# A change to a kernel

A Trainium2 kernel in raw Bass. Each change is traced through the code before it is run; then its result is given, and at the end why.

## The inputs

From the reference program:

~~~python
D_MODEL = 1024
BATCH = 1
SEQ = 512
DEPTH = 1
DEC_BATCH = 8
DEC_SEQ = 8
PAST_LEN = 2048
PAGE_SIZE = 128
CONV_DIM = 512
CONV_WIDTH = 31
N_HEADS = 8
QK_NOPE = 64
QK_ROPE = 32
QK_HEAD = QK_NOPE + QK_ROPE
V_HEAD = 64
Q_LORA = 384
KV_LORA = 256
ROPE_BASE = 10000.0
SCALE = QK_HEAD ** -0.5
Q_BLOCK = 128
D_FF = 2816
EPS = 1e-6
IN_SPLITS = (2 * CONV_DIM,
             2 * CONV_DIM + Q_LORA,
             2 * CONV_DIM + Q_LORA + KV_LORA,
             2 * CONV_DIM + Q_LORA + KV_LORA + QK_ROPE,
             2 * CONV_DIM + Q_LORA + KV_LORA + QK_ROPE + D_MODEL)
IN_COLS = 2 * CONV_DIM + Q_LORA + KV_LORA + QK_ROPE + 2 * D_MODEL
kernel_name = 'macaron_conv_mla_gated_hybrid_step'
~~~

The reference program's inputs, by name, type and shape:

~~~text
x_prompt: float32 [1, 512, 1024]
x_sample: float32 [8, 8, 1024]
cache_ckv: float32 [1, 160, 128, 256]
cache_kpe: float32 [1, 160, 128, 32]
state_conv: float32 [1, 8, 30, 512]
page_table: int32 [8, 16]
norm_ffn1: float32 [1, 1024]
ffn1_w_gu: float32 [1, 1024, 5632]
ffn1_w_down: float32 [1, 2816, 1024]
norm_mix: float32 [1, 1024]
w_in: float32 [1, 1024, 3744]
conv_w: float32 [1, 31, 512]
conv_b: float32 [1, 512]
conv_ln_g: float32 [1, 512]
conv_ln_b: float32 [1, 512]
w_conv_out: float32 [1, 512, 1024]
q_a_norm: float32 [1, 384]
w_uq: float32 [1, 384, 768]
kv_a_norm: float32 [1, 256]
w_uk: float32 [1, 256, 8, 64]
w_uv: float32 [1, 256, 8, 64]
q_head_norm: float32 [1, 96]
k_head_norm: float32 [1, 96]
w_attn_out: float32 [1, 512, 1024]
w_out: float32 [1, 1024, 1024]
norm_ffn2: float32 [1, 1024]
ffn2_w_gu: float32 [1, 1024, 5632]
ffn2_w_down: float32 [1, 2816, 1024]
~~~

## The kernel

This version passes the check below. Parts that the changes do not touch are left out, as marked.

~~~python
from contextlib import ExitStack
import numpy as np
import concourse.bass as bass
from concourse import mybir
F32 = mybir.dt.float32
F32R = mybir.dt.float32r
I32 = mybir.dt.int32
ALU = mybir.AluOpType
ACT = mybir.ActivationFunctionType
AX = mybir.AxisListType.X
ds = bass.ds
P = 128
D = 1024
KD = D // P
TP, NS, DS_ = 512, 8, 8
TS = NS * DS_
T = TP + TS
HALF = T // 2
PT_TILES = TP // P
NT = PT_TILES + 1
DFF = 2816
FT = DFF // P
DK = FT // 2
C = 512
CT = C // P
W = 31
PRE = W - 1
H, DN, DR, DV = 8, 64, 32, 64
DH = DN + DR
QL, KL = 384, 256
LAT = QL + KL + DR
LATC = -(-LAT // P)
PAST, PAGE = 2048, 128
NP = PAST // PAGE
SCALE = float(DH) ** -0.5
EPS = 1e-6
MASKED = -1e30
EXT_S = PRE + TP
SEG = PRE + DS_
EXT = EXT_S + NS * SEG
HQ = H * DS_
RAWS, HIS = 4, 2
G_FFN1, G_MIX, G_FFN2, G_CB, G_LG, G_LB, G_QA = 0, 8, 16, 24, 28, 32, 36
NG = G_QA + QL // P
CONVW = NG
NCOL = NG + CT * W
# ... lines 47 to 59 left out
def layer(nc, x_prompt, x_sample, cache_ckv, cache_kpe, state_conv, page_table, w, const, out):
    ctx = ExitStack()
    with ctx:
        lo_end = nc.sbuf_base
        cursor = [-(-lo_end // 64) * 64]
        def here(nbytes):
            at = cursor[0]
            cursor[0] += -(-nbytes // 32) * 32
            return at
        def place(name, shape, dt, at):
            return nc.alloc_sbuf_tensor_at(name, shape, dt, offset=at)
# ... lines 71 to 73 left out
            return ctx.enter_context(nc.semaphore(name))
        xT = keep("xT", [P, KD, T], F32)
# ... lines 76 to 81 stand in the diff
        causal = keep("causal", [P, P], F32)
        rope = keep("rope", [P, 2, NT, DR // 2], F32)
        cols = keep("cols", [P, NCOL], F32)
        rstd_at = cursor[0]
        rstd = keep("rstd", [P, T], F32)
        sumsq_at = cursor[0]
        sumsq = keep("sumsq", [P, T], F32)
        sq = keep("sq", [P, 2, T], F32)
        ta = keep("ta", [P, T], F32)
        tb_at = cursor[0]
        tb = keep("tb", [P, T], F32)
        kvg_at = cursor[0]
        kvg = keep("kvg", [P, KL], F32)
        gqk = keep("gqk", [P, DH], F32)
        A0 = cursor[0]
        room = nc.sbuf_usable_end - A0
        XB = 4 * KD * T
# ... lines 99 to 107 left out
        gates = place("gates", [P, 2 * KD, T], F32, S1)
        y = place("y", [P, CT, T], F32, S1 + 2 * XB)
        S2 = S1 + 2 * XB + 4 * CT * T
        ext = place("ext", [P, CT, EXT], F32, S2)
# ... lines 112 to 117 left out
        W_AT = S3 + 8192
        state_rows = place("state_rows", [NS // 2 * PRE, 2, C], F32, W_AT)
        u_rows = place("u_rows", [TS, 2, C], F32, W_AT + 8 * C)
        u_new = place("u_new", [P, CT, TS], F32, W_AT + 16 * C)
        w_uq = place("w_uq", [P, QL // P, H * DH], F32, W_AT)
        o_nat = place("o_nat", [P, NT, H * DV], F32, W_AT)
        assert W_AT + 4 * NT * H * DV <= nc.sbuf_usable_end, nc.sbuf_usable_end - W_AT
        q_nat = place("q_nat", [P, NT, H, DH], F32, A0)
# ... lines 126 to 135 stand in the diff
        kT = place("kT", [DH, TP], F32, S2 + 24704)
        den_inv = place("den_inv", [P, PT_TILES], F32, S2 + 27264)
        gk = place("gk", [P, DH], F32, S2 + 26880)
        prob = place("prob", [P, PT_TILES, TP], F32, LAT_AT)
        probT = place("probT", [P, 10, P], F32, LAT_AT + 8192)
        lat_ss = place("lat_ss", [P, 2, NT], F32, S2 + 26752)
        small = place("small", [P, 3, PT_TILES], F32, S2 + 26816)
        q_new = place("q_new", [TS, H, DH], F32, A0)
        rope_rep = place("rope_rep", [TS, H, 4, DR], F32, A0 + 3072)
# ... lines 145 to 153 stand in the diff
        uk_lo = place("uk_lo", [P, KL // P, H * DN], F32R, S2 + 34944)
        q_hi = place("q_hi", [P, 2, KL // P, HQ], F32R, A0 + 33504)
        q_lo = place("q_lo", [P, 2, KL // P, HQ], F32R, A0 + 34528)
        c_nat = place("c_nat", [P, 2, NP, KL], F32, A0)
        diag = place("diag", [HQ, HQ], F32, A0 + 32896)
        kpe_ss = place("kpe_ss", [P, NP], F32, A0 + 33152)
        top = place("top", [HQ, 1], F32, A0 + 33216)
        mx = place("mx", [P, HQ], F32, A0 + 33248)
        kpe_nat = place("kpe_nat", [P, 2, NP, DR], F32, S3)
        kpeT = place("kpeT", [P, 2, P], F32, rstd_at)
# ... lines 164 to 172 stand in the diff
        oT_lo = place("oT_lo", [P, CT, T], F32R, S2 + XB // 2)
        y_hi = place("y_hi", [P, CT, T], F32R, S2 + XB)
        y_lo = place("y_lo", [P, CT, T], F32R, S2 + XB + XB // 2)
        assert S2 + 2 * XB <= S3
# ... lines 177 to 183 left out
        ps = ctx.enter_context(nc.psum_tensor("ps", [P, 8, 512], F32))
        def unit(s):
            return ps[:, 2 * s:2 * s + 2, 0:HALF]
        def halves(ap):
            return ap.rearrange("p (h n) -> p h n", h=2)
# ... lines 189 to 191 left out
        w_in_sem = [sem(f"w_arrived{r}") for r in range(RAWS)]
        w_hi_done, w_lo_done, w_used = sem("w_hi_done"), sem("w_lo_done"), sem("w_used")
        tr_done = sem("tr_done")
        unit_read = sem("unit_read")
# ... lines 196 to 201 left out
        glu_sig, gate_sig = sem("glu_sig"), sem("gate_sig")
        conv_p_step, conv_s_step = sem("conv_p_step"), sem("conv_s_step")
        small_in, uq_in, late_in = sem("small_in"), sem("uq_in"), sem("late_in")
        filled = sem("filled")
# ... lines 206 to 211 left out
        ln_sum, ln_centred, ln_sq, ln_sumsq, ln_inv, ln_root, ln_done, ln_mm = (sem(n) for n in (
            "ln_sum", "ln_centred", "ln_sq", "ln_sumsq", "ln_inv", "ln_root", "ln_done", "ln_mm"))
        masked, maxed, den_done = sem("masked"), sem("maxed"), sem("den_done")
        prep_q, prep_tr, prep_copied, prep_mm, prep_lat, ready_new, uk_split, loop_free = (sem(n) for n in (
# ... lines 216 to 219 left out
        page_mm, page_sq, page_red = (sem(n) for n in ("page_mm", "page_sq", "page_red"))
        pe_tr, pe_copied, scores_read = (sem(n) for n in ("pe_tr", "pe_copied", "scores_read"))
# ... lines 222 to 226 left out
        o_new_mm, oT_tr, oT_h, yh_done, yl_done, mh_done, ml_done, m_sum = (sem(n) for n in (
# ... lines 228 to 230 left out
        rows_done = sem("rows_done")
# ... lines 232 to 240 left out
        n_gate = n_lat + LATC
        n_merge = n_gate + 2 * KD
# ... lines 243 to 250 left out
        q_gate = q_urows + 1
# ... lines 252 to 254 left out
        q_mean = q_qkv + 2 * NT
        q_var = q_mean + 1
# ... lines 257 to 261 left out
        def load_chunk(sp, n, r, src, k0, k1, col, width, wait=True):
# ... lines 263 to 270 left out
        def split_hi(act, n, r, size, free=True):
            act.wait_ge(w_in_sem[r], arrived(n, r))
            if free:
                act.wait_ge(w_used, n - (HIS - 1))
            act.activation(w_hibuf[:, r % HIS, 0:size], w_rawbuf[:, r, 0:size], ACT.Copy).then_inc(w_hi_done, 1)
        def split_lo(pool, n, r, size):
            pool.wait_ge(w_hi_done, n + 1)
            pool.tensor_tensor(w_lobuf[:, r, 0:size], w_rawbuf[:, r, 0:size],
                               w_hibuf[:, r % HIS, 0:size].bitcast(F32), ALU.subtract).then_inc(w_lo_done, 1)
        def product(pe, r, s, kts, hi, lo, width=P, w0=0, first=True, last=True, wait_k=None):
            for i, k in enumerate(kts):
# ... lines 282 to 286 left out
                for j, (a, b) in enumerate(((wh, hi), (wh, lo), (wl, hi))):
                    for h in range(2):
                        mm = pe.matmul(ps[0:width, 2 * s + h, 0:HALF], a, b[:, k, h * HALF:(h + 1) * HALF],
# ... lines 290 to 303 left out
        def _(sp):
# ... lines 305 to 339 left out
            for c in range(LATC):
                n = n_lat + c
                load_chunk(sp, n, n % RAWS, wi, 0, KD, 2 * C + c * P, min(P, LAT - c * P))
            sp.dma_start(w_uk[:, :, :], w["w_uk"][0].rearrange("(k p) h d -> p k (h d)", p=P)).then_inc(small_in, 16)
            sp.dma_start(w_uv[:, :, :], w["w_uv"][0].rearrange("(k p) h d -> p k (h d)", p=P)).then_inc(small_in, 16)
# ... lines 345 to 351 stand in the diff
            for s in range(NS):
                sp.dma_start(out["conv_s"][0, s, PRE - DS_:PRE, :], u_rows[s * DS_:(s + 1) * DS_, 1, :]).then_inc(stored, 16)
            sp.dma_start(out["conv_s"][0, :, 0:PRE - DS_, :], state_conv[0, :, DS_:PRE, :]).then_inc(stored, 16)
            sp.wait_ge(stored, 160)
            sp.dma_start(w_uq[:, :, :], w["w_uq"][0].rearrange("(k p) c -> p k c", p=P)).then_inc(uq_in, 16)
# ... lines 357 to 361 left out
            lc = lat[:, 0:PT_TILES, QL:QL + KL]
            sp.dma_start(out["ckv_p"][0, 0].rearrange("(i p) c -> p i c", p=P), lc).then_inc(stored, 16)
# ... lines 364 to 370 stand in the diff
            sp.wait_ge(uk_split, 1)
            def load_pages(s, b, used=None):
                for g in range(NP // 4):
                    if used is not None:
                        sp.wait_ge(pages_used, used + (g + 1))
                    for k in range(4):
                        t = 4 * g + k
                        page = sp.value_load(pages[0:1, ds(s * NP + t, 1)], min_val=0, max_val=cache_ckv.shape[1] - 1)
                        sp.dma_start(c_nat[:, b, t, :], cache_ckv[0, ds(page, 1), :, :].rearrange("a p c -> (a p) c")).then_inc(page_in[b][g], 16)
                        sp.dma_start(kpe_nat[:, b, t, :], cache_kpe[0, ds(page, 1), :, :].rearrange("a p c -> (a p) c")).then_inc(page_in[b][g], 16)
            load_pages(0, 0)
            load_pages(1, 1)
# ... lines 383 to 389 stand in the diff
                for c in range(4):
                    load_chunk(sp, i * 4 + (n_wout + c), (n_wout + c) % RAWS, wt, 0, KD, i * (4 * P) + c * P, P)
            wv2, wd2 = wview("ffn2_w_gu"), wview("ffn2_w_down")
            with sp.Fori(0, FT // 2) as i:
# ... lines 394 to 405 left out
        def _(pool):
            pool.memset(ones[:, :], 1.0).then_inc(ones_done, 1)
# ... lines 408 to 416 left out
            for c in range(LATC):
                split_lo(pool, n_lat + c, (n_lat + c) % RAWS, KD * min(P, LAT - c * P))
            pool.wait_ge(w_lo_done, n_gate)
            pool.memset(lat[TS:P, PT_TILES, :], 0.0).then_inc(filled, 1)
# ... lines 421 to 428 stand in the diff
                ins.then_inc(pool_step, 1)
                pool.wait_ge(pool_step, steps[0])
            pool.wait_ge(unit_read, q_rows + NT)
# ... lines 432 to 443 stand in the diff
                if n < P:
# ... lines 445 to 453 stand in the diff
                n = P if i < PT_TILES else TS
# ... lines 455 to 457 left out
                pool.tensor_tensor(q_nat[0:n, i], q_nat[0:n, i], gqk[0:n, None, :].broadcast_to([n, H, DH]), ALU.mult)\
                    .then_inc(q_gained, 1)
# ... lines 460 to 469 stand in the diff
            def squares(s, b, uses, prev, nxt):
# ... lines 471 to 473 left out
                    pool.wait_ge(kpe_red, s)
# ... lines 475 to 481 stand in the diff
                lo4(i * 4 + n_wout, n_wout, KD * P)
            with pool.Fori(0, FT // 2) as i:
                lo4(i * 4 + n_ffn2_up, n_ffn2_up, KD * P)
            with pool.Fori(0, KD // 2) as i:
                lo4(i * 4 + n_ffn2_down, n_ffn2_down, DK * P)
        @block.scalar
        def _(act):
# ... lines 489 to 496 left out
            act.dma_start(kvg[:, :], w["kv_a_norm"][0:1, :].broadcast_to([P, KL])).then_inc(const_in, 16)
            act.dma_start(gqk[:, :], w["q_head_norm"][0:1, :].broadcast_to([P, DH])).then_inc(const_in, 16)
            def x_parts(v, t, c, gain, x_hi=x_hi):
# ... lines 500 to 503 left out
                act.activation(sq[:, c % 2:c % 2 + 1, :], tile, ACT.Square).then_inc(sq_done, 1)
                act.activation(x_hi[:, ds(t, 1), :], tile, ACT.Copy, scale=cols[:, ds(t + gain, 1)]).then_inc(xh_done, 1)
# ... lines 506 to 558 left out
            def gate(g):
                act.wait_ge(unit_read, g + (q_gate + 1))
                act.activation(gates[:, ds(g, 1), :], gates[:, ds(g, 1), :], ACT.Sigmoid).then_inc(gate_sig, 1)
# ... lines 562 to 567 left out
                    gate(i * 4 + c)
            for g in range(2 * KD - 4, 2 * KD):
# ... lines 570 to 577 stand in the diff
                ins.then_inc(act_step, 1)
                act.wait_ge(act_step, steps[0])
            act.wait_ge(filled, 2)
# ... lines 581 to 588 left out
            act.activation(lat_ss[:, :, :], lat_ss[:, :, :], ACT.Sqrt).then_inc(lat_root, 1)
# ... lines 590 to 629 left out
            with act.Fori(1, H - 1) as h:
                q_copy(h + 1)
# ... lines 632 to 644 stand in the diff
            def queries_hi(s, b):
                act.activation(q_hi[:, b].rearrange("p k (h q) -> p (k h) q", q=DS_), queries(s), ACT.Copy).then_inc(q_hi_done, 1)
# ... lines 647 to 651 left out
            def soft_act(r, b):
                act.wait_ge(kinv_done, r + 1)
                act.activation(k_inv[:, :, :], k_inv[:, :, :], ACT.Sqrt).then_inc(kroot_done, 1)
                act.activation(s_buf[0:TS, b, NP, :].rearrange("p (h q) -> p h q", q=DS_),
                               s_new[:, :, ds(r, 1), :].rearrange("p h s q -> p h (s q)"), ACT.Copy).then_inc(new_copied, 1)
                yield
                act.wait_ge(shifted, r + 1)
                act.activation(s_buf[:, b, 0:NP, :], s_buf[:, b, 0:NP, :], ACT.Exp, scale=SCALE)
                act.activation(s_buf[0:TS, b, NP, :], s_buf[0:TS, b, NP, :], ACT.Exp, scale=SCALE).then_inc(p_done, 1)
                yield
# ... lines 662 to 664 left out
            def act_seq(s, b, uses, prev, nxt):
                soft = soft_act(s - 1, 1 - b) if prev else None
                for pp in range(NP // 2):
# ... lines 668 to 676 left out
                    for u in range(2):
                        t = 2 * pp + u
                        act.wait_ge(page_mm, s * NP + (t + 1))
                        if not (isinstance(s, int) and s == 0 and t < 2):
                            act.wait_ge(page_red, s * NP + (t - 1))
                        act.activation(sq[:, u, 0:H * DN], ps[:, k_bank(b, t), :], ACT.Square).then_inc(page_sq, 1)
                    if prev and pp in (0, 3):
                        next(soft)
            pages_hi(0, 0)
            kpe_copy(0, 0)
            sequences(act, act_seq)
            for _ in soft_act(NS - 1, 1):
                pass
            def y_silu(c):
                act.wait_ge(ln_done, c + 1)
# ... lines 692 to 697 stand in the diff
            for c in range(CT):
                act.activation(y_hi[:, c, :], y[:, c, :], ACT.Copy).then_inc(yh_done, 1)
            for c in range(CT):
                s = (q_o + c) % 4
                act.wait_ge(oT_tr, c + 1)
                act.activation(oT_hi[:, c, 0:TP], ps[:, 2 * s, :], ACT.Copy)
# ... lines 704 to 709 stand in the diff
                act.activation(m_hi[:, t, :], ta[:, :], ACT.Copy).then_inc(mh_done, 1)
            for t in range(KD):
                if t < KD - 1:
                    next_hi(n_wout + t + 2)
# ... lines 714 to 720 left out
        def _(pe):
# ... lines 722 to 746 left out
            def sums(v):
                pe.wait_ge(acc_done, KD * (v + 1))
                pe.wait_ge(ones_done, 1)
                for b in range(3):
                    mm = pe.matmul(stat[:, b, :], ones[:, :], sumsq[:, b * (T // 3):(b + 1) * (T // 3)], start=True, stop=True)
# ... lines 752 to 824 left out
            for i in range(NT):
                n = P if i < PT_TILES else TS
                q = q_qkv + 2 * i
                s = q % 4
# ... lines 829 to 835 stand in the diff
                pe.wait_ge(unit_read, q - 2)
                for b, wt in enumerate((w_uk, w_uv)[0:1 if i == PT_TILES else 2]):
# ... lines 838 to 850 stand in the diff
                    pe.wait_ge(o_done, h - 1)
# ... lines 852 to 862 left out
            def values(h):
# ... lines 864 to 874 left out
                pe.wait_ge(probT_done, h * 3 + 3)
# ... lines 876 to 882 stand in the diff
            with pe.Fori(1, H - 1) as h:
                scores(h + 1)
# ... lines 885 to 893 stand in the diff
                tr = pe.transpose(ps[:, 1, h * TS:(h + 1) * TS], rope_rep[:, h, :, :].rearrange("p r d -> p (r d)"), ident[0:TS, 0:TS])
            tr.then_inc(prep_tr, 1)
            pe.wait_ge(probT_done, 3 * H)
            for h in range(H):
                for k in range(2):
# ... lines 899 to 905 stand in the diff
            for k in range(2):
                for h in range(H):
                    mm = pe.matmul(ps[:, 3 * k, h * TS:(h + 1) * TS], w_ukT[:, h, k * P:(k + 1) * P], qT_new[:, h, :], start=True, stop=True)
            mm.then_inc(prep_mm, 1)
# ... lines 910 to 915 left out
            def transpose_pair(s, b, uses, pp):
                n = s * (NP // 2) + pp
                if pp % 2 == 0:
                    pe.wait_ge(page_in[b][pp // 2], uses * 128)
# ... lines 920 to 926 left out
            def soft_pe(r, b):
                pe.wait_ge(const_in, 13 * 16)
                pe.wait_ge(max_done, r + 1)
                pe.transpose(ps[0:HQ, 7, 0:P], mx[:, :], ident[:, :]).then_inc(max_tr, 1)
                yield
                pe.wait_ge(diag_done, r + 1)
                pe.matmul(ps[:, 7, 0:HQ], ones[0:HQ, :], diag[:, :], start=True, stop=True).then_inc(max_mm, 1)
                yield
                pe.wait_ge(p_done, r + 1)
                for t in range(NP):
                    for k in range(KL // P):
                        mm = pe.matmul(ps[:, 7, k * HQ:(k + 1) * HQ], c_nat[:, b, t, k * P:(k + 1) * P], s_buf[:, b, t, :], start=t == 0 and k == 0, stop=False)
                    if t % 4 == 3:
                        mm.then_inc(pages_used, 1)
                for k in range(KL // P):
                    pe.matmul(ps[:, 7, k * HQ:(k + 1) * HQ], c_new[:, k * P:(k + 1) * P], s_buf[0:TS, b, NP, :], start=False, stop=False)
                pe.wait_ge(p_summed, r + 1)
                pe.matmul(ps[:, 7, 2 * HQ:3 * HQ], ones[:, :], den_sum[:, :], start=False, stop=False)
                pe.matmul(ps[:, 7, 2 * HQ:3 * HQ], ones[0:TS, :], s_buf[0:TS, b, NP, :], start=False, stop=True).then_inc(lat_mm, 1)
                yield
# ... lines 947 to 951 left out
            def pe_seq(s, b, uses, prev, nxt):
                soft = soft_pe(s - 1, 1 - b) if prev else None
                for pp in range(NP // 2):
# ... lines 955 to 970 left out
                    for u in range(2):
                        t = 2 * pp + u
                        if u == 0:
                            pe.wait_ge(ct_lo, s * (NP // 2) + (pp + 1))
                        if t == 0:
                            pe.wait_ge(q_split, s + 1)
                        if not (isinstance(s, int) and s == 0 and t < 3):
                            pe.wait_ge(page_sq, s * NP + (t - (1 if b == 0 and t < 2 else 2)))
                        for k in range(2):
                            c = (2 * u + k) * P
                            hi, lo = cT_hi[:, pp % 2, c:c + P], cT_lo[:, pp % 2, c:c + P]
                            for j, (a, m, q) in enumerate(((hi, uk_hi, q_hi), (hi, uk_lo, q_lo), (lo, uk_hi, q_hi))):
                                pe.matmul(ps[:, bank, (t % 4) * HQ:(t % 4 + 1) * HQ], a, q[:, b, k, :], start=False, stop=t % 4 == 3 and k == 1 and j == 2)
                                mm = pe.matmul(ps[:, k_bank(b, t), :], a, m[:, k, :], start=k == 0 and j == 0, stop=k == 1 and j == 2)
                        mm.then_inc(page_mm, 1)
            pe.wait_ge(ready_new, 1)
            pe.wait_ge(loop_free, 1)
# ... lines 988 to 995 stand in the diff
                    mm = pe.matmul(ps[0:TS, 6, h * DV:(h + 1) * DV], q_lat[:, k, h].rearrange("p s q -> p (s q)"), w_uv[:, k, h * DV:(h + 1) * DV],
                                   start=k == 0, stop=k == 1)
            mm.then_inc(o_new_mm, 1)
# ... lines 999 to 1006 left out
            for t in range(KD):
                n = n_merge + t
                pe.wait_ge(w_lo_done, n + 1)
                for g, (a, b) in enumerate(((y_hi, y_lo), (oT_hi, oT_lo))):
# ... lines 1011 to 1014 left out
                    mm = product(pe, n % RAWS, q % 4, range(CT), a, b, w0=g * CT)
                mm.then_inc(w_used, 1)
# ... lines 1017 to 1031 left out
        def _(dve):
# ... lines 1033 to 1060 left out
            def scaled(dst, s, rows=P):
                return dve.tensor_tensor(halves(dst), unit(s)[0:rows], halves(rstd[0:rows, :]), ALU.mult)
# ... lines 1063 to 1100 left out
            for j in range(CT):
# ... lines 1102 to 1104 left out
                dve.wait_ge(w_used, n_glu + 2 * j + 1)
                scaled(ta[:, :], s).then_inc(unit_read, 1)
                dve.wait_ge(w_used, n_glu + 2 * j + 2)
                scaled(tb[:, :], (s + 1) % 4).then_inc(unit_read, 1)
# ... lines 1109 to 1111 left out
                dve.tensor_tensor(hist[:, j, :, PRE:SEG], ta[:, TP:T].rearrange("p (s t) -> p s t", t=DS_),
                                  tb[:, TP:T].rearrange("p (s t) -> p s t", t=DS_), ALU.mult).then_inc(ext_done, 1)
            for c in range(LATC):
                rows = min(P, LAT - c * P)
                dve.wait_ge(w_used, n_lat + c + 1)
                scaled(latT[0:rows, c, :], (q_latent + c) % 4, rows).then_inc(unit_read, 1)
            dve.wait_ge(tr_done, KD + 3)
# ... lines 1119 to 1146 stand in the diff
                ins.then_inc(dve_step, 1)
                dve.wait_ge(dve_step, steps[0])
# ... lines 1149 to 1154 left out
            dve.wait_ge(filled, 3)
# ... lines 1156 to 1158 left out
            dve.reciprocal(lat_ss[:, :, :], lat_ss[:, :, :]).then_inc(lat_inv, 1)
# ... lines 1160 to 1172 left out
            for i in range(NT):
# ... lines 1174 to 1176 left out
                dve.scalar_tensor_tensor(c, c, lat_ss[0:n, 1, i:i + 1], kvg[0:n, :], op0=ALU.mult, op1=ALU.mult).then_inc(lat_norm, 1)
            dve.wait_ge(lat_norm, NT)
            dve.tensor_copy(c_new[:, 0:KL], lat[0:TS, PT_TILES, QL:QL + KL])
            for i in range(NT):
                n = P if i < PT_TILES else TS
# ... lines 1182 to 1188 stand in the diff
                n = P if i < PT_TILES else TS
                s = (q_qkv + 2 * i) % 4
                dve.wait_ge(rows_done, 2 * i + 1)
                dve.tensor_copy(q_nat[0:n, i].rearrange("p (b h) d -> p b (h d)", b=2), ps[0:n, 2 * s:2 * s + 2, 0:QL]).then_inc(unit_read, 1)
# ... lines 1193 to 1198 left out
                dve.wait_ge(rows_done, 2 * i + 2)
# ... lines 1200 to 1203 left out
                for m in range(2):
                    for b in range(2):
                        dve.wait_ge(head_sq, 4 * i + 2 * m + b + 1)
                        dve.tensor_reduce(head_ss[0:n, m, i, 4 * b:4 * b + 4], sq[0:n, b, 0:4 * DH].rearrange("p (h d) -> p h d", d=DH), AX, ALU.add)\
                            .then_inc(head_red, 1)
# ... lines 1209 to 1216 stand in the diff
                    ins = dve.tensor_tensor(dst[:, :, :], src[:, 0:PT_TILES, ds(h, 1), :].rearrange("p i h d -> p i (h d)"), inv, ALU.mult)
# ... lines 1218 to 1223 left out
            def maxima(h):
                for i in range(PT_TILES):
                    dve.wait_ge(score_done, h * PT_TILES + (i + 1))
                    blk = ps[:, 2 + i, i * P:(i + 1) * P]
                    dve.tensor_tensor(blk, blk, causal[:, :], ALU.add).then_inc(masked, 1)
# ... lines 1229 to 1232 left out
                dve.tensor_scalar(small[:, 1, :], small[:, 0, :], -SCALE, None, ALU.mult).then_inc(bias_done, 1)
            def inverse_sums(h):
# ... lines 1235 to 1237 left out
                dve.reciprocal(den_inv[:, :], small[:, 2, :]).then_inc(den_done, 1)
            def outputs(h):
# ... lines 1240 to 1242 left out
                src = ps[:, 0, 0:PT_TILES * DV].rearrange("p (i d) -> p i d", d=DV)
                dve.tensor_tensor(dst, src, den_inv[:, :, None].broadcast_to([P, PT_TILES, DV]), ALU.mult).then_inc(o_done, 1)
# ... lines 1245 to 1258 left out
            with dve.Fori(1, H - 2) as h:
                step(h)
                stage(h + 2)
# ... lines 1262 to 1277 stand in the diff
            dve.wait_ge(prep_tr, 1)
            dve.tensor_copy(qT_new[:, :, :].rearrange("p h t -> p (h t)"), ps[0:DN, 0, :]).then_inc(prep_copied, 1)
            dve.wait_ge(filled, 4)
# ... lines 1281 to 1288 left out
            dve.tensor_tensor(uk_lo[:, :, :], w_uk[:, :, :], uk_hi[:, :, :].bitcast(F32), ALU.subtract).then_inc(uk_split, 1)
            dve.wait_ge(prep_mm, 1)
            dve.tensor_copy(q_lat[:, 0].rearrange("p h s q -> p (h s q)"), ps[:, 0, :])
            dve.tensor_copy(q_lat[:, 1].rearrange("p h s q -> p (h s q)"), ps[:, 3, :]).then_inc(prep_lat, 1)
            def queries_lo(s, b):
# ... lines 1294 to 1296 left out
                dve.tensor_tensor(dst, queries(s), hi.bitcast(F32), ALU.subtract).then_inc(q_split, 1)
# ... lines 1298 to 1309 left out
            def soft_dve(r, b):
                def own(ins, k):
                    ins.then_inc(soft_step, 1)
                    dve.wait_ge(soft_step, r * SOFT + k)
                dve.wait_ge(kpe_sq, r + 1)
                dve.tensor_reduce(kpe_ss[:, :], ta[:, 0:NP * DR].rearrange("p (t d) -> p t d", d=DR), AX, ALU.add).then_inc(kpe_red, 1)
                dve.wait_ge(kpe_red, r + 1)
                dve.wait_ge(page_red, (r + 1) * NP)
                own(dve.tensor_tensor(k_inv[:, :, :], page_ss[:, :, :], kpe_ss[:, :, None].broadcast_to([P, NP, H]), ALU.add), 1)
                own(dve.tensor_scalar(k_inv[:, :, :], k_inv[:, :, :], 1.0 / DH, EPS, ALU.mult, ALU.add), 2)
                dve.reciprocal(k_inv[:, :, :], k_inv[:, :, :]).then_inc(kinv_done, 1)
                yield
                dve.wait_ge(kroot_done, r + 1)
                dve.wait_ge(scores_read, (r + 1) * 4)
                sv = s_buf[:, b, 0:NP, :].rearrange("p t (h q) -> p (t h) q", q=DS_)
                own(dve.tensor_tensor(sv, sv, k_inv[:, :, :].rearrange("p t h -> p (t h)")[:, :, None].broadcast_to([P, NP * H, DS_]), ALU.mult), 3)
                dve.wait_ge(new_copied, r + 1)
                dve.tensor_reduce(mx[:, :], s_buf[:, b, :, :].rearrange("p t n -> p n t"), AX, ALU.max).then_inc(max_done, 1)
                yield
                dve.wait_ge(max_tr, r + 1)
                own(dve.tensor_reduce(top[:, :], ps[0:HQ, 7, 0:P], AX, ALU.max), 4)
                dve.tensor_scalar(diag[:, :], ident[0:HQ, 0:HQ], top[:, :], None, ALU.mult).then_inc(diag_done, 1)
                yield
                dve.wait_ge(max_mm, r + 1)
                m = ps[:, 7, None, 0:HQ]
                dve.tensor_tensor(s_buf[:, b, 0:NP, :], s_buf[:, b, 0:NP, :], m.broadcast_to([P, NP, HQ]), ALU.subtract)
                dve.tensor_tensor(s_buf[0:TS, b, NP, :], s_buf[0:TS, b, NP, :], ps[0:TS, 7, 0:HQ], ALU.subtract).then_inc(shifted, 1)
                yield
                dve.wait_ge(p_done, r + 1)
                dve.tensor_reduce(den_sum[:, :], s_buf[:, b, 0:NP, :].rearrange("p t n -> p n t"), AX, ALU.add).then_inc(p_summed, 1)
                yield
                dve.wait_ge(lat_mm, r + 1)
                own(dve.reciprocal(inv_den[:, :], ps[:, 7, 2 * HQ:3 * HQ]), 5)
                inv = inv_den[:, :].rearrange("p (h q) -> p h q", q=DS_)
                for k in range(KL // P):
                    ins = dve.tensor_tensor(q_lat[:, k, :, ds(r, 1), :].rearrange("p h s q -> p h (s q)"),
# ... lines 1346 to 1351 stand in the diff
                    next(soft)
                for pp in range(NP // 2):
                    if pp + 1 < NP // 2 or nxt:
# ... lines 1355 to 1360 stand in the diff
                        dve.tensor_reduce(page_ss[:, t, :], sq[:, u, 0:H * DN].rearrange("p (h d) -> p h d", d=DN), AX, ALU.add).then_inc(page_red, 1)
                    if pp % 2:
                        g = pp // 2
                        dve.tensor_copy(s_buf[:, b, 4 * g:4 * g + 4, :].rearrange("p t n -> p (t n)"), ps[:, 5 + g % 2, 0:4 * HQ]).then_inc(scores_read, 1)
                    if prev and pp in (0, 1, 2, 3, 5):
# ... lines 1366 to 1373 stand in the diff
                dve.wait_ge(yh_done, c + 1)
                dve.tensor_tensor(y_lo[:, c, :], y[:, c, :], y_hi[:, c, :].bitcast(F32), ALU.subtract).then_inc(yl_done, 1)
            for c in range(CT):
# ... lines 1377 to 1379 left out
                dve.tensor_tensor(oT_lo[:, c, TP:T], ps[:, 2 * s + 1, 0:TS], oT_hi[:, c, TP:T].bitcast(F32), ALU.subtract).then_inc(unit_read, 1)
            for t in range(KD):
# ... lines 1382 to 1384 left out
                dve.wait_ge(w_used, n_merge + t + 1)
                dve.tensor_tensor(halves(ta[:, :]), unit(q % 4), halves(gates[:, t, :]), ALU.mult).then_inc(unit_read, 1)
                dve.tensor_tensor(halves(tb[:, :]), unit((q + 1) % 4), halves(gates[:, KD + t, :]), ALU.mult).then_inc(unit_read, 1)
                dve.wait_ge(unit_read, q + 2)
                dve.tensor_tensor(ta[:, :], ta[:, :], tb[:, :], ALU.add).then_inc(m_sum, 1)
                dve.wait_ge(mh_done, t + 1)
                dve.tensor_tensor(m_lo[:, t, :], ta[:, :], m_hi[:, t, :].bitcast(F32), ALU.subtract).then_inc(ml_done, 1)
# ... lines 1392 to 1423 left out
~~~

## The check

Each version is built for the chip and then run in the instruction-level simulator with its race detector on. The run must end, and the outputs must be finite and agree with the reference within bounds. A version can fail by a data race, a semaphore race, a deadlock, NaN or inf, wrong values, a read of memory that it has not written, or a refusal by the build. The simulator fills memory that was never written with NaN and refuses most reads of bytes that still belong to an earlier tile.

## Change 1, to the kernel above

~~~diff
--- before.py
+++ after.py
@@ -76,6 +76,7 @@
         ring_at = here(RAWS * DK * P * 4)
         w_rawbuf = place("w_rawbuf", [P, RAWS, DK * P], F32, ring_at)
         w_lobuf = place("w_lobuf", [P, RAWS, DK * P], F32R, ring_at)
+        hi_at = cursor[0]
         w_hibuf = keep("w_hibuf", [P, HIS, DK * P], F32R)
         ident = keep("ident", [P, P], F32)
         ones = keep("ones", [P, P], F32)
@@ -126,10 +127,10 @@
         k_nat = place("k_nat", [P, NT, H, DH], F32, A0 + 15360)
         q_head = place("q_head", [P, PT_TILES, DH], F32, A0 + 30720)
         k_head = place("k_head", [P, PT_TILES, DH], F32, A0 + 32256)
-        v_nat = place("v_nat", [P, PT_TILES, H * DV], F32, S2)
-        qaT = place("qaT", [P, QL // P, T], F32, S2 + 8192)
+        v_nat = place("v_nat", [P, PT_TILES, H * DV], F32, ring_at)
+        qaT = [place(f"qaT{k}", [P, T], F32, at) for k, at in enumerate((tb_at, sumsq_at, S2 + 22656))]
         cT = place("cT", [P, KL // P, T], F32, S2 + 15104)
-        c_new = place("c_new", [TS, KL], F32, S2 + 20992)
+        c_new = place("c_new", [TS, KL], F32, kvg_at)
         head_ss = place("head_ss", [P, 2, NT, H], F32, S2 + 22048)
         new_mask = place("new_mask", [TS, NS, DS_], F32, S2 + 22400)
         qT = place("qT", [DH, TP], F32, S2 + 22656)
@@ -145,9 +146,9 @@
         qT_new = place("qT_new", [DN, H, TS], F32, A0 + 7168)
         kpeT_new = place("kpeT_new", [DR, TS], F32, A0 + 9216)
         w_ukT = place("w_ukT", [DN, H, KL], F32, A0 + 15360)
-        q_pe = place("q_pe", [P, NS, 4, HQ], F32, S2)
-        q_lat = place("q_lat", [P, KL // P, H, NS, DS_], F32, S2 + 8192)
-        s_buf = place("s_buf", [P, 2, NP + 1, HQ], F32, S2 + 12288)
+        q_pe = place("q_pe", [P, NS, 4, HQ], F32, ring_at)
+        q_lat = place("q_lat", [P, KL // P, H, NS, DS_], F32, hi_at + 4 * DK * P)
+        s_buf = place("s_buf", [P, 2, NP + 1, HQ], F32, S2 + 4 * CT * EXT)
         cT_hi = place("cT_hi", [P, 2, 2 * KL], F32R, S2 + 22656)
         cT_lo = place("cT_lo", [P, 2, 2 * KL], F32R, S2 + 26752)
         uk_hi = place("uk_hi", [P, KL // P, H * DN], F32R, S2 + 30848)
@@ -164,9 +165,12 @@
         page_ss = place("page_ss", [P, NP, H], F32, rstd_at + 1024)
         k_inv = place("k_inv", [P, NP, H], F32, rstd_at + 1536)
         s_new = place("s_new", [TS, H, NS, DS_], F32, sumsq_at)
-        den_sum = place("den_sum", [P, HQ], F32, kvg_at)
-        inv_den = place("inv_den", [P, HQ], F32, kvg_at + 4 * HQ)
+        den_sum = place("den_sum", [P, HQ], F32, A0 + 35552)
+        inv_den = place("inv_den", [P, HQ], F32, A0 + 35808)
         pages = place("pages", [1, NS * NP], I32, tb_at)
+        ln_acc = place("ln_acc", [P, T], F32, S2)
+        ln_stat = place("ln_stat", [P, T], F32, S2 + 4 * T)
+        ln_tmp = place("ln_tmp", [P, 2, T], F32, S2 + 8 * T)
         m_hi = place("m_hi", [P, KD, T], F32R, A0)
         m_lo = place("m_lo", [P, KD, T], F32R, A0 + XB)
         oT_hi = place("oT_hi", [P, CT, T], F32R, S2)
@@ -345,7 +349,7 @@
             with sp.Fori(0, 2 * KD // 4) as i:
                 for c in range(4):
                     load_chunk(sp, i * 4 + (n_gate + c), (n_gate + c) % RAWS, wi, 0, KD, i * (4 * P) + (2 * C + LAT + c * P), P)
-            for t in range(RAWS):
+            for t in range(2):
                 load_merge(t)
             sp.wait_ge(unit_read, q_urows + 1)
             sp.dma_start(out["conv_p"][0, 0], u_rows[0:PRE, 0, :]).then_inc(stored, 16)
@@ -364,7 +368,7 @@
             sp.dma_start(out["kpe_p"][0, 0].rearrange("(i p) c -> p i c", p=P), lat[:, 0:PT_TILES, QL + KL:LAT]).then_inc(stored, 16)
             sp.dma_start(out["ckv_s"][0].rearrange("s t c -> (s t) c"), lat[0:TS, PT_TILES, QL:QL + KL]).then_inc(stored, 16)
             sp.dma_start(out["kpe_s"][0].rearrange("s t c -> (s t) c"), lat[0:TS, PT_TILES, QL + KL:LAT]).then_inc(stored, 16)
-            sp.wait_ge(unit_read, q_var + 1)
+            sp.wait_ge(rows_done, 2 * NT)
             sp.dma_start(pages[:, :], page_table.rearrange("(a s) p -> a (s p)", a=1)).then_inc(pages_in, 16)
             sp.wait_ge(pages_in, 16)
             sp.wait_ge(prep_mm, 2)
@@ -383,7 +387,8 @@
             with sp.Fori(1, NS // 2) as i:
                 for b in range(2):
                     load_pages(i * 2 + b, b, i * 8 + 4 * (b - 2))
-            for t in range(RAWS, KD):
+            sp.wait_ge(page_mm, NS * NP)
+            for t in range(2, KD):
                 load_merge(t)
             wt = wview("w_out")
             with sp.Fori(0, KD // 4) as i:
@@ -421,8 +426,7 @@
             pool.wait_ge(filled, 1)
             with pool.Fori(0, 2 * KD // 4) as i:
                 lo4(i * 4 + n_gate, n_gate, KD * P)
-            for g in range(2):
-                split_lo(pool, n_merge + g, (n_merge + g) % RAWS, KD * P)
+            split_lo(pool, n_merge, n_merge % RAWS, KD * P)
             steps = [0]
             def link(ins):
                 steps[0] += 1
@@ -432,12 +436,6 @@
             pool.memset(lat_ss[:, :, :], 1.0).then_inc(filled, 1)
             pool.memset(head_ss[:, :, :, :], 1.0).then_inc(filled, 1)
             pool.wait_ge(filled, 3)
-            pool.wait_ge(conv_p_step, CT * W)
-            pool.wait_ge(conv_s_step, CT * W)
-            pool.wait_ge(gate_sig, 2 * KD)
-            link(pool.tensor_tensor(sumsq[:, :], y[:, 0, :], y[:, 1, :], ALU.add))
-            link(pool.tensor_tensor(sumsq[:, :], sumsq[:, :], y[:, 2, :], ALU.add))
-            pool.tensor_tensor(sumsq[:, :], sumsq[:, :], y[:, 3, :], ALU.add).then_inc(ln_sum, 1)
             pool.wait_ge(kpe_done, 1)
             for i in range(NT):
                 n = P if i < PT_TILES else TS
@@ -445,9 +443,6 @@
                     pool.wait_ge(k_full, i)
                 pool.tensor_copy(k_nat[0:n, i, :, DN:DH], lat[0:n, i, None, QL + KL:LAT].broadcast_to([n, H, DR])).then_inc(k_full, 1)
             pool.wait_ge(k_full, NT)
-            pool.wait_ge(unit_read, q_mean + 1)
-            for c in range(CT):
-                pool.tensor_tensor(y[:, c, :], y[:, c, :], rstd[:, :], ALU.subtract).then_inc(ln_centred, 1)
             pool.wait_ge(late_in, 32)
             link(pool.tensor_tensor(gqk[:, :], gqk[:, :], gk[:, :], ALU.mult))
             for i in range(NT):
@@ -460,10 +455,8 @@
             pool.wait_ge(q_gained, NT)
             pool.wait_ge(pv_done, H)
             pool.memset(q_pe[:, :, :, :], 0.0).then_inc(filled, 1)
-            pool.wait_ge(ln_root, 1)
-            for c in range(CT):
-                pool.tensor_tensor(y[:, c, :], y[:, c, :], rstd[:, :], ALU.mult).then_inc(ln_done, 1)
-            pool.wait_ge(ln_done, CT)
+            pool.wait_ge(filled, 4)
+            pool.wait_ge(ready_new, 1)
             pool.wait_ge(prep_mm, 2)
             pool.memset(s_buf[TS:P, :, NP, :], MASKED).then_inc(loop_free, 1)
             pool.wait_ge(loop_free, 1)
@@ -475,7 +468,7 @@
                 k = kpe_nat[:, b].rearrange("p t d -> p (t d)")
                 pool.tensor_tensor(ta[:, 0:NP * DR], k, k, ALU.mult).then_inc(kpe_sq, 1)
             sequences(pool, squares)
-            for t in range(2, KD):
+            for t in range(1, KD):
                 n = n_merge + t
                 split_lo(pool, n, n % RAWS, KD * P)
             with pool.Fori(0, KD // 4) as i:
@@ -570,8 +563,7 @@
                 if g + 1 < 2 * KD:
                     gate_hi(g + 1, g + 1)
                 gate(g)
-            for g in range(2):
-                split_hi(act, n_merge + g, (n_merge + g) % RAWS, KD * P)
+            split_hi(act, n_merge, n_merge % RAWS, KD * P)
             steps = [0]
             def link(ins):
                 steps[0] += 1
@@ -632,13 +624,6 @@
                 pT_copy(h)
                 exps(h + 1)
             pT_copy(H - 1)
-            for c in range(CT):
-                act.wait_ge(ln_centred, c + 1)
-                if c >= 2:
-                    act.wait_ge(ln_sumsq, c - 1)
-                act.activation(sq[:, c % 2, :], y[:, c, :], ACT.Square).then_inc(ln_sq, 1)
-            act.wait_ge(ln_inv, 1)
-            act.activation(rstd[:, :], rstd[:, :], ACT.Sqrt).then_inc(ln_root, 1)
             act.wait_ge(prep_tr, 2)
             act.activation(w_ukT[:, :, :].rearrange("p h c -> p (h c)"), ps[0:DN, 4:8, :].rearrange("p b n -> p (b n)"), ACT.Copy).then_inc(ukT_done, 1)
             act.activation(uk_hi[:, :, :], w_uk[:, :, :], ACT.Copy).then_inc(q_hi_done, 1)
@@ -692,6 +677,13 @@
                 act.activation(y[:, c, :], y[:, c, :], ACT.Silu, scale=cols[:, G_LG + c:G_LG + c + 1], bias=cols[:, G_LB + c:G_LB + c + 1])\
                     .then_inc(y_act, 1)
             for c in range(CT):
+                act.wait_ge(ln_centred, c + 1)
+                if c >= 2:
+                    act.wait_ge(ln_sumsq, c - 1)
+                act.activation(ln_tmp[:, c % 2, :], y[:, c, :], ACT.Square).then_inc(ln_sq, 1)
+            act.wait_ge(ln_inv, 1)
+            act.activation(ln_stat[:, :], ln_stat[:, :], ACT.Sqrt).then_inc(ln_root, 1)
+            for c in range(CT):
                 y_silu(c)
             act.wait_ge(lat_read, NS)
             act.wait_ge(y_act, CT)
@@ -704,6 +696,8 @@
                 act.activation(oT_hi[:, c, TP:T], ps[:, 2 * s + 1, 0:TS], ACT.Copy).then_inc(oT_h, 1)
             def next_hi(n):
                 split_hi(act, n, n % RAWS, KD * P if n < n_ffn2_down else DK * P)
+            act.wait_ge(o_new_mm, 1)
+            next_hi(n_merge + 1)
             for t in range(KD):
                 next_hi(n_merge + t + 2)
                 act.wait_ge(m_sum, t + 1)
@@ -829,7 +823,7 @@
                 pe.wait_ge(unit_read, max(q - 3, q_cols + i + 1))
                 for b in range(2):
                     for k in range(QL // P):
-                        mm = pe.matmul(ps[0:n, 2 * s + b, 0:QL], qaT[:, k, i * P:i * P + n], w_uq[:, k, b * QL:(b + 1) * QL],
+                        mm = pe.matmul(ps[0:n, 2 * s + b, 0:QL], qaT[k][:, i * P:i * P + n], w_uq[:, k, b * QL:(b + 1) * QL],
                                        start=k == 0, stop=k == QL // P - 1)
                 mm.then_inc(rows_done, 1)
                 s = (q + 1) % 4
@@ -838,13 +832,11 @@
                     for k in range(KL // P):
                         mm = pe.matmul(ps[0:n, 2 * s + b, :], cT[:, k, i * P:i * P + n], wt[:, k, :], start=k == 0, stop=k == 1)
                 mm.then_inc(rows_done, 1)
-            def column_sums(q, src):
+            def column_sums(q):
                 pe.wait_ge(unit_read, q - 3)
                 for b in range(2):
-                    mm = pe.matmul(ps[:, 2 * (q % 4) + b, 0:HALF], ones[:, :], src[:, b * HALF:(b + 1) * HALF], start=True, stop=True)
+                    mm = pe.matmul(ps[:, 2 * (q % 4) + b, 0:HALF], ones[:, :], ln_acc[:, b * HALF:(b + 1) * HALF], start=True, stop=True)
                 mm.then_inc(ln_mm, 1)
-            pe.wait_ge(ln_sum, 1)
-            column_sums(q_mean, sumsq)
             def scores(h):
                 pe.wait_ge(staged, h + 1)
                 if not (isinstance(h, int) and h < 2):
@@ -876,7 +868,7 @@
                 for b, (i, k) in enumerate(blocks):
                     mm = pe.matmul(ps[:, 0, i * DV:(i + 1) * DV], probT[:, b, :], v_nat[:, k, ds(h * DV, DV)], start=k == 0, stop=k == i)
                 mm.then_inc(pv_done, 1)
-            pe.wait_ge(unit_read, q_mean + 1)
+            pe.wait_ge(unit_read, q_mean)
             scores(0)
             scores(1)
             values(0)
@@ -885,9 +877,7 @@
                 values(h)
             pe.wait_ge(o_done, H - 1)
             values(H - 1)
-            pe.wait_ge(ln_sumsq, CT)
             pe.wait_ge(o_done, H)
-            column_sums(q_var, sumsq)
             pe.wait_ge(prep_q, 1)
             for h in range(H):
                 pe.transpose(ps[0:DN, 0, h * TS:(h + 1) * TS], q_new[:, h, 0:DN], ident[0:TS, 0:TS])
@@ -899,7 +889,6 @@
                     c = h * KL + k * P
                     tr = pe.transpose(ps[0:DN, 4 + c // 512, c % 512:c % 512 + P], w_uk[:, k, h * DN:(h + 1) * DN], ident[:, :])
             tr.then_inc(prep_tr, 1)
-            pe.wait_ge(unit_read, q_var + 1)
             pe.transpose(ps[0:DR, 2, 0:TS], k_nat[0:TS, PT_TILES, 0, DN:DH], ident[0:TS, 0:TS]).then_inc(prep_tr, 1)
             pe.wait_ge(prep_copied, 1)
             pe.wait_ge(ukT_done, 1)
@@ -988,8 +977,16 @@
             transpose_pair(0, 0, 1, 0)
             kpe_transpose(0, 0, 0)
             sequences(pe, pe_seq)
-            for _ in soft_pe(NS - 1, 1):
-                pass
+            pe.wait_ge(page_sq, NS * NP)
+            pe.wait_ge(scores_read, NS * NP // 4)
+            tail = soft_pe(NS - 1, 1)
+            pe.wait_ge(ln_sum, CT)
+            column_sums(q_mean)
+            next(tail)
+            next(tail)
+            pe.wait_ge(ln_sumsq, CT)
+            column_sums(q_var)
+            next(tail)
             pe.wait_ge(lat_read, NS)
             for h in range(H):
                 for k in range(2):
@@ -1119,28 +1116,35 @@
             s = q_urows % 4
             dve.tensor_copy(u_rows[0:PRE, 0, :], ps[0:PRE, 2 * s, :])
             dve.tensor_copy(u_rows[:, 1, :], ps[0:TS, 2 * s + 1, :]).then_inc(unit_read, 1)
-            def tap(ct, k):
-                src = ext[:, ds(ct, 1), k:k + TP]
+            def tap(ct, k, done):
+                src = ext[:, ds(ct, 1), ds(k, TP)]
                 dst = y[:, ds(ct, 1), 0:TP]
-                src_s = ext[:, ds(ct, 1), EXT_S:EXT].rearrange("p c (s t) -> p (c s) t", t=SEG)[:, :, k:k + DS_]
+                src_s = seg_view(ct, k)
+                cw = cols[:, ds(ct * W + k + CONVW, 1)]
                 dst_s = y[:, ds(ct, 1), TP:T].rearrange("p c (s t) -> p (c s) t", t=DS_)
-                cw = cols[:, ds(ct * W + (CONVW + k), 1)]
-                if k == 0:
+                if done is None:
                     bias = cols[:, ds(ct + G_CB, 1)]
                     dve.tensor_scalar(dst, src, cw, bias, ALU.mult, ALU.add).then_inc(conv_p_step, 1)
                     dve.tensor_scalar(dst_s, src_s, cw, bias, ALU.mult, ALU.add).then_inc(conv_s_step, 1)
                 else:
-                    dve.wait_ge(conv_p_step, ct * W + k)
+                    dve.wait_ge(conv_p_step, done)
                     dve.scalar_tensor_tensor(dst, src, cw, dst, op0=ALU.mult, op1=ALU.add).then_inc(conv_p_step, 1)
-                    dve.wait_ge(conv_s_step, ct * W + k)
+                    dve.wait_ge(conv_s_step, done)
                     dve.scalar_tensor_tensor(dst_s, src_s, cw, dst_s, op0=ALU.mult, op1=ALU.add).then_inc(conv_s_step, 1)
+            def seg_view(ct, k):
+                return ext[:, ds(ct, 1), EXT_S:EXT].rearrange("p c (s t) -> p (c s) t", t=SEG)[:, :, ds(k, DS_)]
             dve.wait_ge(ext_done, CT)
-            with dve.Fori(0, CT) as i:
-                for c in range(4):
-                    dve.wait_ge(w_used, i * 4 + (n_gate + c + 1))
-                    scaled(gates[:, ds(i * 4 + c, 1), :].rearrange("p g t -> p (g t)"), (q_gate + c) % 4).then_inc(unit_read, 1)
-                    for k in range(c * W // 4, (c + 1) * W // 4):
-                        tap(i, k)
+            with dve.Fori(0, CT // 2) as i:
+                for c in range(8):
+                    dve.wait_ge(w_used, i * 8 + (n_gate + c + 1))
+                    scaled(gates[:, ds(i * 8 + c, 1), :].rearrange("p g t -> p (g t)"), (q_gate + c) % 4).then_inc(unit_read, 1)
+                    for k in range(c * W // 8, (c + 1) * W // 8):
+                        tap(i, k, i * W + k if k else None)
+            def late_taps(k):
+                n = CT // 2 * W
+                for c in range(CT // 2):
+                    first = isinstance(k, int) and k == 0
+                    tap(CT // 2 + c, k, None if first else k * 2 + (n - 1 + c))
             steps = [0]
             def link(ins):
                 steps[0] += 1
@@ -1182,7 +1186,7 @@
                 s = (q_cols + i) % 4
                 dve.wait_ge(tr_done, KD + 4 + NT + i)
                 for k in range(QL // P):
-                    dve.tensor_scalar(qaT[:, k, i * P:i * P + n], ps[:, 2 * s, k * P:k * P + n], cols[:, G_QA + k:G_QA + k + 1], None, ALU.mult)
+                    dve.tensor_scalar(qaT[k][:, i * P:i * P + n], ps[:, 2 * s, k * P:k * P + n], cols[:, G_QA + k:G_QA + k + 1], None, ALU.mult)
                 dve.tensor_copy(cT[:, 0, i * P:i * P + n], ps[:, 2 * s, QL:QL + n])
                 dve.tensor_copy(cT[:, 1, i * P:i * P + n], ps[:, 2 * s + 1, 0:n]).then_inc(unit_read, 1)
             for i in range(NT):
@@ -1209,8 +1213,6 @@
             dve.wait_ge(head_red, 4 * NT)
             link(dve.tensor_scalar(head_ss[:, :, :, :], head_ss[:, :, :, :], 1.0 / DH, EPS, ALU.mult, ALU.add))
             dve.reciprocal(head_ss[:, :, :, :], head_ss[:, :, :, :]).then_inc(head_inv, 1)
-            dve.wait_ge(ln_mm, 1)
-            dve.tensor_scalar(halves(rstd[:, :]), unit(q_mean % 4), 1.0 / C, None, ALU.mult).then_inc(unit_read, 1)
             def stage(h):
                 for m, (dst, src) in enumerate(((q_head, q_nat), (k_head, k_nat))):
                     inv = head_ss[:, m, 0:PT_TILES, ds(h, 1)].broadcast_to([P, PT_TILES, DH])
@@ -1262,16 +1264,6 @@
             step(H - 2)
             inverse_sums(H - 1)
             outputs(H - 1)
-            dve.wait_ge(ln_sq, 1)
-            dve.tensor_copy(sumsq[:, :], sq[:, 0, :]).then_inc(ln_sumsq, 1)
-            for c in range(1, CT):
-                dve.wait_ge(ln_sq, c + 1)
-                dve.wait_ge(ln_sumsq, c)
-                dve.tensor_tensor(sumsq[:, :], sumsq[:, :], sq[:, c % 2, :], ALU.add).then_inc(ln_sumsq, 1)
-            dve.wait_ge(ln_mm, 2)
-            dve.tensor_scalar(halves(rstd[:, :]), unit(q_var % 4), 1.0 / C, EPS, ALU.mult, ALU.add).then_inc(unit_read, 1)
-            dve.wait_ge(unit_read, q_var + 1)
-            dve.reciprocal(rstd[:, :], rstd[:, :]).then_inc(ln_inv, 1)
             inv = head_ss[0:TS, 0, PT_TILES, :, None].broadcast_to([TS, H, DH])
             link(dve.tensor_tensor(q_new[:, :, :], q_nat[0:TS, PT_TILES], inv, ALU.mult))
             dve.tensor_copy(rope_rep[:, :, :, :], q_new[:, :, None, DN:DH].broadcast_to([TS, H, 4, DR])).then_inc(prep_q, 1)
@@ -1346,6 +1338,7 @@
                                             ps[:, 7, k * HQ:(k + 1) * HQ].rearrange("p (h q) -> p h q", q=DS_), inv, ALU.mult)
                 ins.then_inc(lat_read, 1)
                 yield
+            EARLY = W - 4 * (NS - 2)
             def dve_seq(s, b, uses, prev, nxt):
                 soft = soft_dve(s - 1, 1 - b) if prev else None
                 if prev:
@@ -1355,6 +1348,11 @@
                         pages_lo(s * (NP // 2) + (pp + 1), (pp + 1) % 2)
                     if pp == 4 and nxt:
                         queries_lo(s + 1, 1 - b)
+                    if isinstance(s, int) and s == 0:
+                        if pp < EARLY:
+                            late_taps(pp)
+                    elif nxt and pp % 2 == 0:
+                        late_taps(s * 4 + (EARLY - 4 + pp // 2))
                     for u in range(2):
                         t = 2 * pp + u
                         dve.wait_ge(page_sq, s * NP + (t + 1))
@@ -1366,8 +1364,37 @@
                         next(soft)
             pages_lo(0, 0)
             sequences(dve, dve_seq)
-            for _ in soft_dve(NS - 1, 1):
-                pass
+            tail = soft_dve(NS - 1, 1)
+            dve.wait_ge(conv_p_step, CT * W)
+            dve.wait_ge(conv_s_step, CT * W)
+            for c in range(1, CT):
+                if c > 1:
+                    dve.wait_ge(ln_sum, c - 1)
+                dve.tensor_tensor(ln_acc[:, :], y[:, 0, :] if c == 1 else ln_acc[:, :], y[:, c, :], ALU.add).then_inc(ln_sum, 1 if c < CT - 1 else 2)
+            next(tail)
+            dve.wait_ge(ln_mm, 1)
+            dve.tensor_scalar(halves(ln_stat[:, :]), unit(q_mean % 4), 1.0 / C, None, ALU.mult).then_inc(unit_read, 1)
+            next(tail)
+            dve.wait_ge(unit_read, q_mean + 1)
+            for c in range(CT):
+                dve.tensor_tensor(y[:, c, :], y[:, c, :], ln_stat[:, :], ALU.subtract).then_inc(ln_centred, 1)
+            next(tail)
+            dve.wait_ge(ln_sq, 1)
+            dve.tensor_copy(ln_acc[:, :], ln_tmp[:, 0, :]).then_inc(ln_sumsq, 1)
+            for c in range(1, CT):
+                dve.wait_ge(ln_sq, c + 1)
+                dve.wait_ge(ln_sumsq, c)
+                dve.tensor_tensor(ln_acc[:, :], ln_acc[:, :], ln_tmp[:, c % 2, :], ALU.add).then_inc(ln_sumsq, 1)
+            next(tail)
+            dve.wait_ge(ln_mm, 2)
+            dve.tensor_scalar(halves(ln_stat[:, :]), unit(q_var % 4), 1.0 / C, EPS, ALU.mult, ALU.add).then_inc(unit_read, 1)
+            dve.wait_ge(unit_read, q_var + 1)
+            dve.reciprocal(ln_stat[:, :], ln_stat[:, :]).then_inc(ln_inv, 1)
+            next(tail)
+            dve.wait_ge(ln_root, 1)
+            for c in range(CT):
+                dve.tensor_tensor(y[:, c, :], y[:, c, :], ln_stat[:, :], ALU.mult).then_inc(ln_done, 1)
+            next(tail)
             dve.wait_ge(o_new_mm, 1)
             dve.tensor_copy(o_nat[0:TS, PT_TILES, :], ps[0:TS, 6, :]).then_inc(new_stored, 1)
             for c in range(CT):
~~~

### Trace

1. Hunks in order.
- `hi_at` names the start of `w_hibuf`.
- `v_nat` and `q_pe` move to `ring_at`; `qaT` becomes three tensors at `tb_at`, `sumsq_at`, `S2 + 22656`; `c_new` moves to `kvg_at`.
- `q_lat` moves to `hi_at + 4 * DK * P`; `s_buf` to `S2 + 4 * CT * EXT`.
- `den_sum`, `inv_den` move to `A0 + 35552`, `A0 + 35808`; new `ln_acc`, `ln_stat`, `ln_tmp` at `S2`.
- SP: preloads 2 merge chunks; `pages` load waits `rows_done >= 10`; chunks 2..7 wait `page_mm >= 128`.
- Pool and ACT: one early split; LayerNorm leaves Pool; `s_buf` memset waits `ready_new`; ACT squares move to the tail; `next_hi(n_merge + 1)` after `o_new_mm`.
- PE: `qaT[k]`, `column_sums` on `ln_acc`, interleaved with the last `soft_pe`.
- DVE: taps of tiles 2 and 3 move into the sequence loop; LayerNorm runs in the tail.

2. Byte map after `S2`. `EXT` = 542 + 304 = 846, so `ext` is 13536 bytes, 3384 per tile. Tiles 2, 3 (6768..13536) must now live through the page loop. `s_buf` spans 13536..22240. `cT` starts at 15104, `head_ss` spans 22048..22368, `new_mask` starts at 22400. So `s_buf` covers `cT` and part of `head_ss`. The Pool memset touches slot `b=1, NP` at 21984..22240, over `head_ss`; it now waits `ready_new >= 1` and `prep_mm >= 2`. The increment of `ready_new` is left out. `ln_*` span 0..9216 of `ext` and are written only after `conv_p_step` and `conv_s_step` reach 124. `q_lo` ends at `A0 + 35552`, exactly where `den_sum` begins.

3. `c_new` over `kvg`. DVE reads `kvg` in the `lat_norm` loop, then `dve.wait_ge(lat_norm, NT)` precedes the copy into `c_new`. That wait orders the overwrite. `den_sum` and `inv_den` have left those bytes.

4. `v_nat` in the ring. A slot is 1408 × 4 = 5632 bytes; `v_nat` and `q_pe` take 8192 bytes, slots 0 and 1. Which slots do the two preloaded chunks use? `n_merge = n_gate + 16`, and the definition of `n_lat` is left out. `LATC` = 6; if `n_lat % 4` is 0 then `n_merge % 4` is 2 and the preloads use slots 2 and 3, but this cannot be formed from printed lines. Either way, the gate chunks used slots 0 and 1. Their last readers are PE products, and DVE waits `w_used` up to `n_gate + 16` in the gate loop before it writes `v_nat`. Chunks 2..7 reload after `page_mm >= 128`; whether the last `q_pe` read precedes that increment lies in omitted lines of `pe_seq`.

5. `q_lat` over slot 1 of `w_hibuf`. `r % HIS` for `n_merge` must be 0, again dependent on `n_merge`. `next_hi(n_merge + 1)` writes the other slot only after `act.wait_ge(o_new_mm, 1)`, the last PE read of `q_lat`. `split_hi` waits `w_used >= n_merge`, met long before. In the loop, `next_hi(n_merge + 2)` waits `w_used >= n_merge + 1`; PE needs `w_lo_done >= n_merge + 1`, given early by Pool. Pool's `split_lo` for `n_merge + 1` waits `w_hi_done >= n_merge + 2`, supplied by the new call. No cycle there.

6. `qaT[2]` over `qT` at 22656..24960 (also the first 256 bytes of `kT` at 24704). DVE writes it before the QKV matmuls; `qT` is written in the head loop, after DVE has waited `rows_done` for all tiles and staged. The writers of `qT`, `kT` are left out. `qaT[0]` over `tb`: `pages` overwrites it after `rows_done >= 10`, which the last QKV matmuls increment. Earlier `tb` readers end with the DVE GLU products, behind `ext_done >= CT`. `qaT[1]` over `sumsq`: its earlier PE reader `sums` fed `rstd`, already consumed by DVE.

7. Tap counts. The early loop gives 62 increments on each step semaphore. `EARLY` = 31 − 24 = 7. Sequence 0 runs k = 0..6. Sequences 1..6 run k = 4s + 3 + 0..3: s = 1 gives 7..10, s = 6 gives 27..30. All 31 taps are covered, total 124.

8. Waits in `late_taps`. k = 0 raises the count to 63 (c = 0) and 64 (c = 1). For k = 1, c = 0 waits 2 + 61 = 63, c = 1 waits 64. For k = 30: 121 and 122, reaching 124. Each value names the previous tap on the same tile. Can a different increment meet 63? All increments come from DVE, and the Trainium skill, page "PSUM — Partial Sum Buffer", states the VectorE queue is strict FIFO; the count 63 is therefore the c = 0 tap. Register forms: `ct * W + k + CONVW` and `ds(k, TP)` with a loop k stay in range, k + 512 ≤ 542 and k + 8 ≤ 38. The free-dim register offsets are in SBUF on fp32, legal; register use grows inside the DVE loop, by an amount not countable here.

9. Removed waits. Pool's `gate_sig >= 16` and conv waits leave. The DVE merge reads `gates` after `w_used` and, earlier, `yh_done` from ACT, which follows all sigmoids in ACT's stream through many waits. PE's `unit_read >= q_mean` before `scores(0)` covers all QKV evacuations. The removed `unit_read >= q_var + 1` guarded bank reuse by the variance sums, now absent there; bank 2 last held scores, behind `probT_done >= 3 * H`. The removal also dropped SP's wait on it; SP still waits `prep_mm >= 2` and `uk_split`.

10. Tail PSUM. `column_sums(q_mean)` and `(q_var)` write units `q_mean % 4` and `q_var % 4`, while `soft_pe` uses bank 7. If either were unit 3, it would share bank 7 with `soft_pe`. `q_mean = q_qkv + 10`, with `q_qkv` left out, so the units cannot be formed. Banks 0..6 are released by `page_sq >= 128` and `scores_read >= 32`. Later, `o_new` in bank 6 follows `lat_read >= 8`, after both DVE reads of the sums.

11. Tail ordering. DVE: sums give `ln_sum` 1, 2, then 4; waits are 1, 2, and PE waits 4. First `next` needs `page_red`, `kpe_sq`. `ln_mm >= 1` comes from PE without further need. Second `next` needs `kroot_done`, from ACT's `soft_act` first part. Centre, then third `next` needs `max_tr`, which PE issues after `max_done`.

12. Is there a cycle through ACT? ACT runs `soft_act(NS - 1, 1)` to the end before the squares, so it waits `shifted >= 8` first. DVE, after the third `next` (diag), waits `ln_sq >= 1`. `shifted` is incremented in segment four of `soft_dve`: segments are kinv, max, diag, shifted, p_summed, lat. In the tail the first `next` is kinv, the second max, the third diag, then `dve.wait_ge(ln_sq, 1)`, and only the fourth `next`, after the `ln_sumsq` chain, gives `shifted`. ACT's lines are `for _ in soft_act(NS - 1, 1): pass`, unchanged, containing `act.wait_ge(shifted, r + 1)`, and the Square loop incrementing `ln_sq` stands after `def y_silu`, that is after this loop. So ACT waits `shifted >= 8` before any `ln_sq`; DVE waits `ln_sq >= 1` before the eighth `shifted`. `ln_sq` has no other incrementer, since the earlier ACT block is removed. Both engines stop; PE then stops at `ln_sumsq >= CT`.

13. Weighing. The cycle of step 12 is certain on every schedule and rests on printed lines only. The open points (ring slots, `q_pe` reload, `head_ss` under `s_buf`, unit 3) would come earlier but are only possible and depend on omitted lines. The forecast is a deadlock in the tail between ACT on `shifted` and DVE on `ln_sq`.

Verdict before the run: it deadlocks (chance of passing: 3 in 100).

### Result

The version deadlocked.

~~~text
DeadlockException: Deadlock detected!
simulate(): machine quiescent with 17 timeline(s) still parked — deadlock:
  core 0 I-11786: parked on SemWait { wait: SyncWait { sync_type: semaphore, id: 150, ant_name: Some("ln_sq"), wait_mode: sem_ge_imm, wait_value: Some(1), wait_reg: None }, receive_overhead_ns: 7 }
  core 0 I-1887: parked on SemWait { wait: SyncWait { sync_type: semaphore, id: 108, ant_name: Some("w_used"), wait_mode: sem_ge_imm, wait_value: Some(91), wait_reg: None }, receive_overhead_ns: 0 }
  core 0 I-2299: parked on SemWait { wait: SyncWait { sync_type: semaphore, id: 106, ant_name: Some("w_hi_done"), wait_mode: sem_ge_imm, wait_value: Some(92), wait_reg: None }, receive_overhead_ns: 35 }
  core 0 I-3387: parked on SemWait { wait: SyncWait { sync_type: semaphore, id: 197, ant_name: Some("shifted"), wait_mode: sem_ge_imm, wait_value: Some(8), wait_reg: None }, receive_overhead_ns: 8 }
[cut]
~~~

## Trying a fix

Step 12 found this fault: DVE is parked on `ln_sq` at 1 and ACT on `shifted` at 8, inside the drained `soft_act(NS - 1, 1)`. A repair has to put ACT's squares between the two parts of `soft_act`, matching the order already written in DVE's tail.

~~~diff
--- before.py
+++ after.py
@@ -671,6 +671,6 @@
             kpe_copy(0, 0)
             sequences(act, act_seq)
-            for _ in soft_act(NS - 1, 1):
-                pass
+            tail = soft_act(NS - 1, 1)
+            next(tail)
             def y_silu(c):
                 act.wait_ge(ln_done, c + 1)
@@ -682,4 +682,5 @@
                     act.wait_ge(ln_sumsq, c - 1)
                 act.activation(ln_tmp[:, c % 2, :], y[:, c, :], ACT.Square).then_inc(ln_sq, 1)
+            next(tail)
             act.wait_ge(ln_inv, 1)
             act.activation(ln_stat[:, :], ln_stat[:, :], ACT.Sqrt).then_inc(ln_root, 1)
~~~

ACT now gives `kroot_done` and `new_copied`, squares after `ln_centred`, then waits `shifted` and gives `p_done` before `ln_inv`. DVE and PE offer these in the same order, so the cycle is gone. No count or address changes. The remaining risk is a race that the stop hid, such as `gates` without Pool's `gate_sig` wait, or a bank clash of the two column sums if a unit is 3. Both look less likely than a pass. Chance of passing: 85 in 100.

The patched version passed the check.

The run confirms the interleaving: the cycle is gone, and the outputs agree in the simulator (the patched version was not run on a chip). The patch cures the fault. It moves ACT's `shifted` wait, with the two exponentials behind it, below the Square loop and adds no wait, so the interleaved tail stays, and every moved tensor and tap is kept. The words "has to" in the try are too strict: that order is needed only while DVE's tail stays as it is. Moving DVE's `ln_sq` waits behind its fourth `next(tail)`, with PE's `ln_sumsq` wait and second column sum placed to match, would break the same cycle; this was not run. The forecast's doubts about `gates` and unit 3 brought no report; neither was tested alone.

## Why change 1 failed

The rule comes from the code: a `wait_ge` holds back what follows in that engine's stream, so two streams that wait on each other must place their waits and increments in compatible order. Before the change the whole drain of `soft_act` was safe, because the squares and the `ln_sq` waits stood before the page loop.

A chip would hang too (not run): the Trainium skill, page "Debugging Trainium Hangs", names unsatisfiable semaphore waits as a cause of hangs.

The trace in hindsight. Step 12 decided it, and it holds. One clause of step 13 is false: it places the unit 3 doubt before the cycle, which holds for `column_sums(q_mean)` only, since `column_sums(q_var)` stands behind `pe.wait_ge(ln_sumsq, CT)`. Steps 4, 5, 6, 7 and 10 rested partly on left-out lines (`n_lat`, the writers of `qT`, `sequences`, `k_bank`, `q_qkv`). If `w_hi_done` 92 is Pool's wait for `n_merge + 1`, as is likely, `n_merge` is 90: preloads in ring slots 2 and 3 and `r % HIS` 0, which answers the slot questions of steps 4 and 5. The patched version ran to the end with both column sums, and nothing was reported on them, on the last `q_pe` read, on `s_buf` over `head_ss` or on the dropped `gate_sig` wait. The lines that would show why are not all printed.

To carry over. When a raw Bass change interleaves new work into one engine's generator with `next(...)` calls, number the segments and check every partner engine's stream: a partner that still drains its generator whole may wait on a later segment before it gives the increment the new work needs.
